# Transformer block with top-k attention, mLSTM branch, Strassen feed-forward and gated embedding

A Trainium2 kernel in Tile, and a series of changes to it. Each change is traced through the code, then its result is given.

The kernel processes 512 tokens of width 1024. It transposes `x` into `xH` and `xL`, scores keys with an indexer, keeps 128 keys per query through `choose`, and runs attention over eight (i, g) units while gate projections fill the tensor engine. An mLSTM cell, an output projection, a Strassen-Winograd feed-forward and a gated embedding follow, with two layer norms. Most products are three matmuls over high and low float32r parts, accumulated in eight PSUM banks split into `acc` (3), `aux` (1) and `misc` (4). SBUF pools open and close like stacks from the left and right, and the framework derives all semaphores and slot waits from the tile accesses in code order.

## The inputs

The reference program's inputs, by name, type and shape:

~~~text
x: float32 [1, 512, 1024]
p: float32 [1, 1, 512, 256]
positions: int32 [1, 512]
w_in: float32 [1, 1024, 5328]
conv_w: float32 [1, 4, 1024]
conv_b: float32 [1, 1024]
b_igate: float32 [1, 4]
b_fgate: float32 [1, 4]
ml_norm_g: float32 [1, 512]
w_up_a: float32 [1, 512, 1024]
w_up_b: float32 [1, 512, 1024]
w_out: float32 [1, 1024, 1024]
ln1_g: float32 [1, 1024]
ln1_b: float32 [1, 1024]
w_ff1: float32 [1, 1024, 4096]
w_ff2: float32 [1, 4096, 1024]
w_ple_gate: float32 [1, 1024, 1024]
w_ple_proj: float32 [1, 256, 1024]
ln2_g: float32 [1, 1024]
ln2_b: float32 [1, 1024]
~~~

## The kernel

This version passes the check below.

~~~python
from contextlib import ExitStack
import concourse.bass as bass
import concourse.tile as tile
from concourse import mybir
from concourse._compat import with_exitstack
F32 = mybir.dt.float32
F32R = mybir.dt.float32r
I32 = mybir.dt.int32
AF = mybir.ActivationFunctionType
OP = mybir.AluOpType
PSUM = bass.MemoryType.PSUM
P = 128
S = 512
D = 1024
NT = S // P
KD = D // P
HEADS = 8
HD = 64
ML_H = 4
ML_D = 128
DFF = 4096
PLE = 256
TOPK = 128
ALPHA = 2.0 ** 0.25
EPS = 1e-5
IDX_W = (8 ** -0.5) * (64 ** -0.5)
NEG_CAUSAL = -3.0e38
NEG_TAKEN = -3.3e38
MASKED = -1.0e30
C_AQ, C_AK, C_AV, C_IQ, C_IK, C_IW = 0, 512, 576, 640, 1152, 1216
C_MQ, C_MK, C_MV, C_MI, C_MF, C_MO, C_GA, C_GB = 1224, 1736, 2248, 2760, 2764, 2768, 3280, 4304
PI_LO = 3.1415925
TWO_PI = 6.283185307179586
C1 = 6.28125
C2 = 0.0019350051879882812
C3 = TWO_PI - C1 - C2
MAGIC = 12582912.0
INV_FREQ = (
    0x3f800000, 0x3f3ff911, 0x3f0ff59a, 0x3ed7e89b, 0x3ea1e89b, 0x3e72d423, 0x3e361887, 0x3e088d77,
    0x3dcccccd, 0x3d99940d, 0x3d6655c2, 0x3d2cba15, 0x3d0186e3, 0x3cc2434f, 0x3c91ad39, 0x3c5a7bf2,
    0x3c23d70a, 0x3bf5b9b0, 0x3bb8449c, 0x3b8a2e77, 0x3b4f3e38, 0x3b1b690d, 0x3ae91528, 0x3aaec98e,
    0x3a83126f, 0x3a44948c, 0x3a136a16, 0x39dd1725, 0x39a5cb60, 0x3978a815, 0x393a7753, 0x390bd472)
def f(ap):
    return ap.bitcast(F32)
@with_exitstack
def block_kernel(ctx: ExitStack, tc: tile.TileContext, t, out):
    nc = tc.nc
    te, ve, se, ge, sy = nc.tensor, nc.vector, nc.scalar, nc.gpsimd, nc.sync
    x_d = t["x"][0]
    p_d = t["p"][0, 0]
    w_in = t["w_in"][0]
    out_d = out[0]
    def pool(name, bufs=1, **kw):
        return tc.alloc_tile_pool(name=name, bufs=bufs, **kw)
    def open_pool(name, side=None, space=None, reuse="tile"):
        kw = {}
        if side:
            kw["side"] = side
        if space:
            kw["space"] = space
        cm = tc.tile_pool(name=name, bufs=1, reuse_waits=reuse, **kw)
        p = cm.__enter__()
        return p, (lambda: cm.__exit__(None, None, None))
    ps_pool, close_ps = open_pool("ps", space=PSUM)
    def acc(name):
        return ps_pool.tile([P, 512], F32, tag="acc", bufs=3, name=name)
    def aux(name):
        return ps_pool.tile([P, 512], F32, tag="aux", bufs=1, name=name)
    def misc(name):
        return ps_pool.tile([P, 512], F32, tag="misc", bufs=4, name=name)
    const, close_const = open_pool("const", side="left")
    gpool, close_g = open_pool("g", side="left")
    ypool, close_y = open_pool("y", side="left")
    xpool, close_x = open_pool("xT", side="left")
    wpool, close_w = open_pool("w1", side="left")
    rawpool, close_raw = open_pool("raw", side="right")
    big, close_big = open_pool("big", side="right")
    att, close_att = open_pool("att", side="right")
    def gtile(name, dtype=F32R):
        return gpool.tile([P, S], dtype, tag="g", bufs=16, name=name)
    def split(src, hi, lo, lo_eng=None):
        se.copy(hi, src)
        (lo_eng or ve).tensor_sub(lo, src, f(hi))
    def raw_tile(shape, name):
        return rawpool.tile(shape, F32, tag="wr", bufs=3, name=name)
    def load_w(src, a, b, name, lo_eng=None, pl=None, bufs=3):
        pl = pl or wpool
        raw = raw_tile([P, a, b], name + "r")
        if isinstance(src, list):
            c = 0
            for s_ in src:
                sy.dma_start(raw[:, :, c:c + s_.shape[-1]], s_)
                c += s_.shape[-1]
        else:
            sy.dma_start(raw, src)
        hi = pl.tile([P, a, b], F32R, tag="wh", bufs=bufs, name=name + "h")
        lo = pl.tile([P, a, b], F32R, tag="wl", bufs=bufs, name=name + "l")
        se.copy(hi, raw)
        (lo_eng or ge).tensor_sub(lo, raw, f(hi))
        return hi, lo
    def chunked(src):
        return src.rearrange("(k p) c -> p k c", p=P)
    def mm3(ps, sh, sl, mh, ml, first, last, **kw):
        te.matmul(ps, sh, mh, start=first, stop=False, **kw)
        te.matmul(ps, sh, ml, start=False, stop=False, **kw)
        te.matmul(ps, sl, mh, start=False, stop=last, **kw)
    def transpose4(dst, src, k0):
        for k in range(4):
            te.transpose(dst[:, k * P:(k + 1) * P], src[:, (k0 + k) * P:(k0 + k + 1) * P], ident)
    ident = const.tile([P, P], F32, name="ident")
    ge.memset(ident, 1.0)
    ge.affine_select(out=ident, in_=ident, compare_op=OP.is_equal, fill=0.0, base=0,
                     pattern=[[-1, P]], channel_multiplier=1)
    bias0 = const.tile([P, P], F32, name="bias0")
    ge.memset(bias0, 0.0)
    ge.affine_select(out=bias0, in_=bias0, compare_op=OP.is_ge, fill=MASKED, base=0,
                     pattern=[[-1, P]], channel_multiplier=1)
    idle = aux("idle")
    for _ in range(14):
        te.transpose(idle[:, 0:P], ident, ident)
    mhalf = const.tile([P, 8], F32, name="mhalf")
    ve.memset(mhalf, -0.5)
    yaHL = ypool.tile([P, 8, S], F32R, tag="y", name="yaHL")
    yaH, yaL = yaHL[:, 0:4], yaHL[:, 4:8]
    xH = xpool.tile([P, KD, S], F32R, name="xH")
    xL = xpool.tile([P, KD, S], F32R, name="xL")
    xrs = big.tile([P, NT, D], F32, tag="big", bufs=1, name="xrs")
    for i in range(NT):
        xr = xrs[:, i]
        sy.dma_start(xr, x_d[i * P:(i + 1) * P, :])
        for kk in range(2):
            ps = misc("xps")
            transpose4(ps, xr, kk * 4)
            v = ps.rearrange("p (k q) -> p k q", k=4)
            split(v, xH[:, kk * 4:kk * 4 + 4, i * P:(i + 1) * P], xL[:, kk * 4:kk * 4 + 4, i * P:(i + 1) * P])
    def swapped(ap, n):
        a = ap.ap
        return bass.AP(tensor=ap.tensor, offset=ap.offset + 32, ap=[list(a[0]), [64, n], [-32, 2], [1, 32]])
    def rope(ps, i, n, dst, eng):
        t1 = att.tile([P, n, 2, 32], F32, tag="t1", bufs=1, name="t1")
        t2 = att.tile([P, n, 2, 32], F32, tag="t2", bufs=2, name="t2")
        c = cosd[:, i].rearrange("p a b -> p (a b)")
        ve.tensor_mul(t1.rearrange("p n a b -> p n (a b)"), ps.rearrange("p (n d) -> p n d", n=n),
                      c[:, None, :].to_broadcast([P, n, 64]))
        ve.tensor_mul(t2, swapped(ps, n), sind[:, i][:, None].to_broadcast([P, n, 2, 32]))
        d0, d1 = dst[:, :, 0, :], dst[:, :, 1, :]
        eng.tensor_add(d0, t1.rearrange("p n a b -> p n (a b)"), t2.rearrange("p n a b -> p n (a b)"))
        se.copy(d1, d0)
    def form_a(cols, name, lo_eng=None, first=0):
        width = sum(c[1] for c in cols)
        banks = {i: (aux if i == 0 else acc)(name + str(i)) for i in range(first, NT)}
        for kk in range(4):
            rows = w_in[kk * 256:(kk + 1) * 256]
            wh, wl = load_w([chunked(rows[:, c0:c0 + n]) for c0, n in cols], 2, width, name + "w", lo_eng)
            for i in banks:
                for k in range(2):
                    kg = kk * 2 + k
                    mm3(banks[i][:, :width], xH[:, kg, i * P:(i + 1) * P], xL[:, kg, i * P:(i + 1) * P],
                        wh[:, k, :], wl[:, k, :], kg == 0, kg == KD - 1)
        return banks
    def stacks(src, n, name, tag, bufs):
        st = att.tile([P, n, P], F32R, tag=tag, bufs=bufs, name=name)
        for g in range(n // 4):
            ps = misc(name + "p")
            transpose4(ps, src.rearrange("p n a b -> p (n a b)"), g * 4)
            v = ps.rearrange("p (h q) -> p h q", h=4)
            o = st[:, g * 4:g * 4 + 4, :]
            se.copy(o, v)
            ve.tensor_sub(o[64:128], v[64:128], f(o[64:128]))
        return st
    kiH = att.tile([P, S], F32R, name="kiH")
    kiL = att.tile([P, S], F32R, name="kiL")
    kaH = att.tile([P, S], F32R, name="kaH")
    kaL = att.tile([P, S], F32R, name="kaL")
    vHL = att.tile([P, NT, P], F32R, name="vHL")
    vH0 = att.tile([P, NT, P], F32R, name="vH0")
    ge.memset(f(vH0), 0.0)
    wi = const.tile([P, NT, HEADS], F32, name="wi")
    b1 = form_a([(C_AK, 128), (C_IK, 72), (C_MI, 2 * ML_H)], "kv")
    ifp = xpool.tile([P, NT, P], F32, tag="grow", name="ifp")
    ge.memset(ifp, 0.0)
    for i in range(NT):
        se.copy(ifp[:, i, 0:64].rearrange("p (a b) -> p a b", a=2)[:, :, 0:ML_H],
                b1[i][:, 200:208].rearrange("p (a b) -> p a b", a=2))
    pos_i = const.tile([P, NT], I32, name="pos_i")
    sy.dma_start(pos_i, t["positions"][0].rearrange("(i p) -> p i", p=P))
    invf = const.tile([P, 32], F32, name="invf")
    sy.dma_start(invf, bass.AP(tensor=t["inv_freq"].tensor, offset=t["inv_freq"].offset, ap=[[0, P], [1, 32]]))
    cosd = const.tile([P, NT, 2, 32], F32, name="cosd")
    sind = const.tile([P, NT, 2, 32], F32, name="sind")
    pos_f = const.tile([P, NT], F32, name="pos_f")
    ve.tensor_copy(pos_f, pos_i)
    ang = att.tile([P, NT, 32], F32, tag="t1", bufs=1, name="ang")
    ve.tensor_mul(ang, pos_f[:, :, None].to_broadcast([P, NT, 32]), invf[:, None, :].to_broadcast([P, NT, 32]))
    for which in range(2):
        kq = att.tile([P, NT, 32], F32, tag="t2", bufs=2, name="kq")
        rr = att.tile([P, NT, 32], F32, tag="rl", bufs=2, name="rr")
        if which:
            ve.tensor_scalar(kq, ang, 1.0 / TWO_PI, 0.25, op0=OP.mult, op1=OP.add)
            ve.tensor_scalar(kq, kq, MAGIC, MAGIC, op0=OP.add, op1=OP.subtract)
        else:
            ve.tensor_scalar(kq, ang, 1.0 / TWO_PI, MAGIC, op0=OP.mult, op1=OP.add)
            ve.tensor_scalar(kq, kq, MAGIC, None, op0=OP.subtract)
        ve.scalar_tensor_tensor(rr, kq, -C1, ang, op0=OP.mult, op1=OP.add)
        ve.scalar_tensor_tensor(rr, kq, -C2, rr, op0=OP.mult, op1=OP.add)
        ve.scalar_tensor_tensor(rr, kq, -C3, rr, op0=OP.mult, op1=OP.add)
        if which:
            ve.tensor_scalar(rr, rr, TWO_PI / 4, None, op0=OP.add)
        ve.tensor_scalar(kq, rr, TWO_PI / 2, -TWO_PI, op0=OP.is_gt, op1=OP.mult)
        ve.tensor_add(rr, rr, kq)
        ve.tensor_scalar(kq, rr, -TWO_PI / 2, TWO_PI, op0=OP.is_lt, op1=OP.mult)
        ve.tensor_add(rr, rr, kq)
        ve.tensor_scalar(rr, rr, -PI_LO, PI_LO, op0=OP.max, op1=OP.min)
        if which:
            se.activation(cosd[:, :, 0, :], rr, AF.Sin)
            ve.tensor_copy(cosd[:, :, 1, :], cosd[:, :, 0, :])
        else:
            se.activation(sind[:, :, 1, :], rr, AF.Sin)
            ve.tensor_scalar(sind[:, :, 0, :], sind[:, :, 1, :], -1.0, None, op0=OP.mult)
    cw = const.tile([P, 4, 8], F32, name="cw")
    cb = const.tile([P, 8], F32, name="cb")
    cwr = att.tile([5, 1024], F32, tag="pr", bufs=3, name="cwr")
    sy.dma_start(cwr[0:4], t["conv_w"][0])
    sy.dma_start(cwr[4:5], t["conv_b"])
    pcw = misc("pcw")
    for c in range(8):
        te.transpose(pcw[:, c * 8:c * 8 + 5], cwr[:, c * P:(c + 1) * P], ident[:5, :5])
    pv = pcw[:, :64].rearrange("p (c j) -> p j c", j=8)
    ve.tensor_copy(cw, pv[:, 0:4, :])
    ve.tensor_copy(cb, pv[:, 4, :])
    for i in range(NT):
        ve.tensor_scalar(wi[:, i, :], b1[i][:, 192:200], IDX_W, None, op0=OP.mult)
        ps = misc("kp")
        for n, o in enumerate((128, 0)):
            k2 = att.tile([P, 1, 2, 64], F32, tag="k2", bufs=2, name="k2")
            rope(b1[i][:, o:o + 64], i, 1, k2, ve)
            te.transpose(ps[:, n * P:(n + 1) * P], k2.rearrange("p n a b -> p (n a b)"), ident)
        split(ps[:, 0:P], kiH[:, i * P:(i + 1) * P], kiL[:, i * P:(i + 1) * P])
        split(ps[:, P:2 * P], kaH[:, i * P:(i + 1) * P], kaL[:, i * P:(i + 1) * P])
        split(b1[i][:, 64:128], vHL[:, i, 0:64], vHL[:, i, 64:128])
        se.copy(vH0[:, i, 0:64], b1[i][:, 64:128])
    aqq = big.tile([P, 2, NT, S], F32, tag="big", bufs=1, name="aqq")
    aq = aqq[:, 0]
    q2s = [aqq[:, 1, 2 * j:2 * j + 2].rearrange("p a (h b c) -> p (a h) b c", b=2, c=64) for j in range(2)]
    biases = {0: bias0}
    scores = {}
    b3 = form_a([(C_IQ, 512)], "iq", first=1)
    for i in range(1, NT):
        n = (i + 1) * P
        q2 = q2s[i % 2]
        rope(b3[i], i, HEADS, q2, ve)
        st = stacks(q2, HEADS, "qi", "qs", 2)
        sc = att.tile([P, n], F32, name=f"sc{i}")
        for h in range(HEADS):
            ps = misc("lg")
            te.matmul(ps[:, :n], st[:, h, :], kiH[:, :n], start=True, stop=False)
            te.matmul(ps[:, :n], st[:, h, :], kiL[:, :n], start=False, stop=True)
            rl = att.tile([P, S], F32, tag="rl", bufs=2, name="rl")[:, :n]
            se.activation(rl, ps[:, :n], AF.Relu)
            if h == 0:
                ve.tensor_scalar(sc, rl, wi[:, i, h:h + 1], None, op0=OP.mult)
            else:
                ve.scalar_tensor_tensor(sc, rl, wi[:, i, h:h + 1], sc, op0=OP.mult, op1=OP.add)
        ge.affine_select(out=sc[:, i * P:], in_=sc[:, i * P:], compare_op=OP.is_ge, fill=NEG_CAUSAL, base=0,
                         pattern=[[-1, P]], channel_multiplier=1)
        scores[i] = sc
    def choose(i):
        sc = scores[i]
        for r in range(TOPK // 8):
            m8 = att.tile([P, 8], F32, tag="m8", bufs=4, name="m8")
            ve.max(m8, sc)
            ve.match_replace(out=sc, in_to_replace=m8, in_values=sc, imm_value=NEG_TAKEN)
        ve.tensor_scalar(sc, sc, NEG_TAKEN, MASKED, op0=OP.not_equal, op1=OP.mult)
        biases[i] = sc
    bi = const.tile([ML_H, 1], F32, name="bi")
    bf = const.tile([ML_H, 1], F32, name="bf")
    am = xpool.tile([ML_H, S], F32, name="am")
    amHL = xpool.tile([36, S], F32R, name="amHL")
    cols = xpool.tile([P, NT, 8], F32, name="cols")
    sel = xpool.tile([36, ML_H, P], F32R, name="sel")
    def row_gates():
        pif = acc("pif")
        for i in range(NT):
            te.transpose(pif[:, i * P:(i + 1) * P], ifp[:, i, :], ident)
        se.dma_start(bi, t["b_igate"][0][:, None])
        se.dma_start(bf, t["b_fgate"][0][:, None])
        zf = att.tile([ML_H, S], F32, tag="rl", bufs=2, name="zf")
        l1 = att.tile([ML_H, S], F32, tag="rl", bufs=2, name="l1")
        bb = att.tile([ML_H, S], F32, tag="t1", bufs=1, name="bb")
        ve.tensor_scalar(zf, pif[32:32 + ML_H], bf, None, op0=OP.add)
        ve.scalar_tensor_tensor(l1, zf, -1.0, zf, op0=OP.mult, op1=OP.max)
        se.activation(l1, l1, AF.Exp, scale=-1.0)
        se.activation(l1, l1, AF.Ln, bias=1.0)
        ve.scalar_tensor_tensor(zf, zf, 0.0, l1, op0=OP.min, op1=OP.subtract)
        ve.memset(l1, 0.0)
        ve.tensor_tensor_scan(bb, zf, l1, 0.0, op0=OP.add, op1=OP.add)
        ve.scalar_tensor_tensor(zf, pif[:ML_H], bi, bb, op0=OP.add, op1=OP.subtract)
        ve.tensor_tensor_scan(am, zf, l1, 0.0, op0=OP.max, op1=OP.max)
        ve.tensor_add(bb, bb, am)
        se.activation(bb, bb, AF.Exp, scale=-1.0)
        ve.tensor_scalar(am, am, -1.0, None, op0=OP.mult)
        ge.memset(f(amHL), 0.0)
        se.copy(amHL[0:ML_H], am)
        ve.tensor_sub(amHL[32:36], am, f(amHL[0:ML_H]))
        pc = misc("pc")
        for i in range(NT):
            te.transpose(pc[:, i * 8:i * 8 + 4], zf[:, i * P:(i + 1) * P], ident[:ML_H, :ML_H])
            te.transpose(pc[:, i * 8 + 4:i * 8 + 8], bb[:, i * P:(i + 1) * P], ident[:ML_H, :ML_H])
        ve.tensor_copy(cols, pc[:, :32].rearrange("p (i c) -> p i c", c=8))
        ge.memset(f(sel), 0.0)
        for base in (0, -32):
            ge.affine_select(out=sel, in_=f(sel), compare_op=OP.not_equal, fill=1.0, base=base,
                             pattern=[[-1, ML_H], [0, P]], channel_multiplier=1)
    gates = {}
    def gate(d, which):
        c0 = (C_GA, C_GB)[which] + d * P
        wh, wl = load_w(chunked(w_in[:, c0:c0 + P]), KD, P, "wg")
        pg = acc("pg")
        for k in range(KD):
            mm3(pg, wh[:, k, :], wl[:, k, :], xH[:, k, :], xL[:, k, :], k == 0, k == KD - 1)
        th = gtile("th", F32)
        se.activation(th, pg, AF.Tanh, scale=0.5)
        gates[d, which] = th
    dense = [(d, which) for d in range(KD) for which in range(2)]
    def scores_of(i, g):
        n = (i + 1) * P
        prs = []
        st8 = att.tile([P, 3, 4], F32, tag="st8", bufs=3, name="st8")
        for par in range(2):
            pr = att.tile([P, 2, S], F32, tag="pr", bufs=3, name="pr")
            for hh in range(2):
                h = g * 4 + hh * 2 + par
                c = par * 2 + hh
                ps = misc("sp")
                te.matmul(ps[:, :n], qs[i][:, h, :], kaH[:, :n], start=True, stop=False)
                te.matmul(ps[:, :n], qs[i][:, h, :], kaL[:, :n], start=False, stop=True)
                sm = att.tile([P, S], F32, tag="sm", bufs=2, name="sm")[:, :n]
                ve.tensor_tensor_reduce(out=sm, in0=ps[:, :n], in1=biases[i], op0=OP.add, op1=OP.min,
                                        scale=-0.125, scalar=3.0e38, accum_out=st8[:, 0, c:c + 1])
                se.activation(pr[:, hh, :n], sm, AF.Exp, bias=st8[:, 0, c:c + 1], scale=-1.0,
                              accum_out=st8[:, 1, c:c + 1])
            ve.reciprocal(st8[:, 2, par * 2:par * 2 + 2], st8[:, 1, par * 2:par * 2 + 2])
            for hh in range(2):
                c = par * 2 + hh
                se.activation(pr[:, hh, :n], pr[:, hh, :n], AF.Copy, scale=st8[:, 2, c:c + 1])
            prs.append(pr)
        return prs
    def values_of(i, g, prs):
        yps = aux("yps")
        for j in range(i + 1):
            ps = misc("ptp")
            for slot in range(4):
                te.transpose(ps[:, slot * P:(slot + 1) * P], prs[slot // 2][:, slot % 2, j * P:(j + 1) * P], ident)
            pH = att.tile([P, 4 * P], F32R, tag="ptH", bufs=2, name="ptH")
            pL = att.tile([P, 4 * P], F32R, tag="ptL", bufs=2, name="ptL")
            split(ps, pH, pL)
            te.matmul(yps, vHL[:, j], pH, start=j == 0, stop=False)
            te.matmul(yps, vH0[:, j], pL, start=False, stop=j == i)
        up_ = att.tile([64, 4 * P], F32, tag="sm", bufs=2, name="yup")
        ys = att.tile([P, 2, P], F32, tag="ysum", bufs=1, name="ysum")
        se.copy(up_, yps[64:128])
        for par in range(2):
            c = slice(par * 2 * P, (par + 1) * 2 * P)
            ve.tensor_add(ys[par * 64:(par + 1) * 64], yps[0:64, c].rearrange("p (a b) -> p a b", a=2),
                          up_[:, c].rearrange("p (a b) -> p a b", a=2))
        o = (slice(None), slice(2 * g, 2 * g + 2), slice(i * P, (i + 1) * P))
        split(ys, yaH[o], yaL[o], ve)
    units = [(i, g) for i in range(NT) for g in range(2)]
    todo = list(dense)
    b4 = form_a([(C_AQ, 512)], "aq")
    qs = []
    for _ in range(2):
        gate(*todo.pop(0))
    for i in range(NT):
        se.copy(aq[:, i, :], b4[i])
    def queries(i, eng=ge):
        q2 = q2s[i % 2]
        rope(aq[:, i, :], i, HEADS, q2, eng)
        qs.append(stacks(q2, HEADS, "qa", "qs", 2))
    def cell_inputs(half):
        if half == 0:
            va = big.tile([P, NT, ML_H, 2, 130], F32R, tag="big", bufs=1, name="va")
            ge.memset(f(va[:, :, :, 0, P:]), 1.0)
            ge.memset(f(va[:, :, :, 1, P:]), 0.0)
            cell.append(va)
        va = cell[0]
        banks = [acc("mv0"), acc("mv1")]
        c0 = C_MV + half * 256
        for kk in range(2):
            wh, wl = load_w(chunked(w_in[kk * 512:(kk + 1) * 512, c0:c0 + 256]), 4, 256, "mvw")
            for i in range(NT):
                for k in range(4):
                    kg = kk * 4 + k
                    mm3(banks[i // 2][:, i % 2 * 256:i % 2 * 256 + 256], xH[:, kg, i * P:(i + 1) * P], xL[:, kg, i * P:(i + 1) * P],
                        wh[:, k, :], wl[:, k, :], kg == 0 and i % 2 == 0, kg == KD - 1, skip_group_check=True)
            if kk == 0:
                yield
        for i in range(NT):
            split(banks[i // 2][:, i % 2 * 256:i % 2 * 256 + 256].rearrange("p (h c) -> p h c", h=2),
                  va[:, i, 2 * half:2 * half + 2, 0, 0:P], va[:, i, 2 * half:2 * half + 2, 1, 0:P])
        yield
    cell = []
    values = [step for half in range(2) for step in [cell_inputs(half)] * 2]
    def fill(n):
        for _ in range(n):
            if todo:
                gate(*todo.pop(0))
            elif values:
                next(values.pop(0))
    queries(0, ve)
    choose(1)
    prs = scores_of(*units[0])
    for n, (i, g) in enumerate(units):
        if g == 0 and i + 2 < NT:
            choose(i + 2)
        if g == 0 and i + 1 < NT:
            queries(i + 1)
        if n == 4:
            row_gates()
        if n + 1 < len(units):
            nxt = scores_of(*units[n + 1])
        fill(2)
        values_of(i, g, prs)
        prs = nxt
    fill(len(todo) + len(values))
    va = cell[0]
    close_att()
    ml, close_ml = open_pool("ml", side="right")
    og = ml.tile([P, NT, 512], F32, name="og")
    grow = xpool.tile([P, 512], F32, tag="grow", name="grow")
    gd = t["ml_norm_g"]
    sy.dma_start(grow, bass.AP(tensor=gd.tensor, offset=gd.offset, ap=[[0, P], [1, 512]]))
    def output_gate():
        b6 = form_a([(C_MO, 512)], "mo")
        for i in range(NT):
            se.activation(og[:, i, :], b6[i], AF.Tanh, scale=0.5)
        for i in range(NT):
            ve.scalar_tensor_tensor(og[:, i, :], og[:, i, :], 1.0, grow, op0=OP.add, op1=OP.mult)
    def conv_silu(c, name):
        wh, wl = load_w(chunked(w_in[:, C_MQ + c * P:C_MQ + (c + 1) * P]), KD, P, name)
        ps = acc(name + "c")
        for k in range(KD):
            mm3(ps, wh[:, k, :], wl[:, k, :], xH[:, k, :], xL[:, k, :], k == 0, k == KD - 1)
        a = ml.tile([P, S], F32, tag="cva", bufs=2, name="cva")
        se.activation(a, ps, AF.Identity, bias=cb[:, c:c + 1], scale=cw[:, 3, c:c + 1])
        for sh in range(1, 4):
            ve.scalar_tensor_tensor(a[:, sh:], ps[:, :S - sh], cw[:, 3 - sh, c:c + 1], a[:, sh:],
                                    op0=OP.mult, op1=OP.add)
        th = ml.tile([P, S], F32, tag="cvt", bufs=2, name="cvt")
        se.activation(th, a, AF.Tanh, scale=0.5)
        ve.scalar_tensor_tensor(a, th, 1.0, a, op0=OP.add, op1=OP.mult)
        hi = ml.tile([P, S], F32R, tag=name + "h", bufs=2, name=name + "h")
        lo = ml.tile([P, S], F32R, tag=name + "l", bufs=2, name=name + "l")
        split(a, hi, lo)
        return hi, lo
    def cell_weights(h, qk):
        (qh, ql), (kh, kl) = qk
        nab = aux("nab")
        te.matmul(nab, sel[:, h, :], amHL, start=True, stop=True)
        ws = []
        for j in range(NT):
            n = S - j * P
            ps = misc("st")
            mm3(ps[:, :n], kh[:, j * P:(j + 1) * P], kl[:, j * P:(j + 1) * P], qh[:, j * P:], ql[:, j * P:], True, True)
            e = ml.tile([P, S], F32, tag="e", bufs=4, name="e")[:, :n]
            se.activation(e, nab[:, j * P:], AF.Exp, bias=cols[:, j, h:h + 1])
            ge.affine_select(out=e[:, :P], in_=e[:, :P], compare_op=OP.is_ge, fill=0.0, base=0,
                             pattern=[[1, P]], channel_multiplier=-1)
            ve.scalar_tensor_tensor(e, ps[:, :n], 0.25 * ML_D ** -0.5, e, op0=OP.mult, op1=OP.mult)
            wh = ml.tile([P, n], F32R, tag=f"wH{j}", bufs=1, name="wH")
            wl = ml.tile([P, n], F32R, tag=f"wL{j}", bufs=1, name="wL")
            split(e, wh, wl)
            ws.append((wh, wl))
        return ws
    ybH, ybL = xH[:, 0:4], xL[:, 0:4]
    hns = {}
    def cell_values(h, ws):
        sm = ml.tile([P, NT, 8], F32, tag="smm", bufs=2, name="smm")
        mvv = ml.tile([P, NT, 2], F32, tag="mvv", bufs=2, name="mvv")
        hn = ml.tile([P, NT, 130], F32, tag="hn", bufs=4, name="hn")
        for i in range(NT):
            ps = misc("hp")[:, 0:260]
            for j in range(i + 1):
                o = (i - j) * P
                te.matmul(ps, ws[j][0][:, o:o + P], va[:, j, h], start=j == 0, stop=False)
                te.matmul(ps[:, 0:130], ws[j][1][:, o:o + P], va[:, j, h, 0], start=False, stop=j == i)
            se.copy(hn[:, i, :], ps[:, 130:260])
            ve.tensor_add(hn[:, i, :], ps[:, 0:130], hn[:, i, :])
            st6 = ml.tile([P, 6], F32, tag="st6", bufs=3, name="st6")
            ve.bn_stats(st6, hn[:, i, 0:P])
            ve.bn_aggr(mvv[:, i, :], st6)
        ve.scalar_tensor_tensor(sm[:, :, 1], hn[:, :, P], -1.0, hn[:, :, P], op0=OP.mult, op1=OP.max)
        ve.tensor_max(sm[:, :, 1], sm[:, :, 1], cols[:, :, 4 + h])
        ve.reciprocal(sm[:, :, 2], sm[:, :, 1])
        ve.tensor_mul(sm[:, :, 3], mvv[:, :, 1], sm[:, :, 2])
        ve.tensor_mul(sm[:, :, 3], sm[:, :, 3], sm[:, :, 2])
        ve.tensor_scalar(sm[:, :, 3], sm[:, :, 3], EPS, None, op0=OP.add)
        ge.tensor_tensor(out=sm[:, :, 4], in0=sm[:, :, 3], in1=mhalf[:, 0:NT], op=OP.pow)
        ve.tensor_mul(sm[:, :, 5], sm[:, :, 4], sm[:, :, 2])
        for i in range(NT):
            ve.tensor_scalar(hn[:, i, 0:P], hn[:, i, 0:P], mvv[:, i, 0:1], sm[:, i, 5:6], op0=OP.subtract, op1=OP.mult)
        hns[h] = hn
    def cell_out(h):
        hn = hns[h]
        ve.tensor_mul(hn[:, :, 0:P], hn[:, :, 0:P], og[:, :, h * P:(h + 1) * P])
        ps = misc("ybp")
        for i in range(NT):
            te.transpose(ps[:, i * P:(i + 1) * P], hn[:, i, 0:P], ident)
        ys = ml.tile([P, S], F32, tag="cvt", bufs=2, name="ybs")
        se.activation(ys, ps, AF.Copy, scale=0.5)
        split(ys, ybH[:, h], ybL[:, h])
    def up(d, which, yH, yL):
        uh, ul = load_w(chunked(t[("w_up_a", "w_up_b")[which]][0][:, d * P:(d + 1) * P]), 4, P, "wu")
        pu = acc("pu")
        for k in range(4):
            mm3(pu, uh[:, k, :], ul[:, k, :], yH[:, k, :], yL[:, k, :], k == 0, k == 3)
        m = gates[d, which]
        ve.scalar_tensor_tensor(m, m, 1.0, pu, op0=OP.add, op1=OP.mult)
    qk = [(conv_silu(0, "mq"), conv_silu(4, "mk"))]
    for h in range(ML_H):
        ws = cell_weights(h, qk[h])
        if h + 1 < ML_H:
            qk.append((conv_silu(h + 1, "mq"), conv_silu(h + 5, "mk")))
        else:
            output_gate()
        cell_values(h, ws)
    for d in range(4):
        up(d, 0, yaH, yaL)
    for h in range(3):
        cell_out(h)
    for d in range(4, KD):
        up(d, 0, yaH, yaL)
    cell_out(3)
    close_ml()
    close_big()
    w2, close_w2 = open_pool("w2", side="right")
    def load_half(src, k, hh, name, lo_eng=None, pl=None):
        return load_w(chunked(src[k * 256:(k + 1) * 256, hh * 512:(hh + 1) * 512]), 2, 512, name, lo_eng or ve, pl or w2, 4)
    mpool, close_m = open_pool("m", side="right")
    ms = []
    for d in range(KD):
        up(d, 1, ybH, ybL)
        m = mpool.tile([P, S], F32, tag="m", bufs=4, name="m")
        ve.tensor_add(m, gates[d, 0], gates[d, 1])
        mh, ml_ = gtile("mH"), gtile("mL")
        se.activation(mh, m, AF.Copy, scale=0.5)
        ve.scalar_tensor_tensor(ml_, m, 0.5, f(mh), op0=OP.mult, op1=OP.subtract)
        ms.append((mh, ml_))
    close_m()
    close_w()
    close_x()
    close_y()
    hpool, close_h = open_pool("h", side="left")
    r = hpool.tile([P, NT, D], F32, name="r")
    HB11, HB21, HB22, HT1, HT2, HT3, HT4 = range(7)
    hcH = hpool.tile([P, 7, 4, 256], F32R, tag="hcH", name="hcH")
    hcL = hpool.tile([P, 7, 4, 256], F32R, tag="hcL", name="hcL")
    hbp, close_hb = open_pool("hb", side="left")
    ln, close_ln = open_pool("ln", side="left")
    wb, close_wb = open_pool("wb", side="right")
    dpool, close_d = open_pool("scratch", space=bass.MemoryType.DRAM)
    def row(name, pl):
        a = t[name]
        tl = pl.tile([P, D], F32, name=name + "row")
        se.dma_start(tl, bass.AP(tensor=a.tensor, offset=a.offset, ap=[[0, P], [1, D]]))
        return tl
    g1, be1 = row("ln1_g", ln), row("ln1_b", ln)
    def layer_norm(pl, src, dst, g, b, done=None, pieces=2, cut=D):
        st = pl.tile([P, pieces, 6], F32, tag="lst", bufs=2, name="lst")
        n = D // pieces
        for q in range(pieces):
            ve.bn_stats(st[:, q, :], src[:, q * n:(q + 1) * n])
        ag = pl.tile([P, 6], F32, tag="lag", bufs=2, name="lag")
        ve.bn_aggr(ag[:, 0:2], st.rearrange("p a b -> p (a b)"))
        ve.tensor_scalar(ag[:, 2:3], ag[:, 1:2], EPS, None, op0=OP.add)
        ge.tensor_tensor(out=ag[:, 3:4], in0=ag[:, 2:3], in1=mhalf[:, 0:1], op=OP.pow)
        if cut < D:
            ve.tensor_scalar(ag[:, 4:5], ag[:, 0:1], -1.0, None, op0=OP.mult)
            ge.tensor_mul(ag[:, 5:6], ag[:, 4:5], ag[:, 3:4])
            c = slice(cut, D)
            se.activation(src[:, c], src[:, c], AF.Identity, bias=ag[:, 5:6], scale=ag[:, 3:4])
            ge.tensor_mul(src[:, c], src[:, c], g[:, c])
            ge.tensor_add(dst[:, c], src[:, c], b[:, c])
        for c in (slice(0, min(cut, 512)), slice(512, cut)):
            if c.stop > c.start:
                ve.scalar_tensor_tensor(src[:, c], src[:, c], ag[:, 0:1], g[:, c], op0=OP.subtract, op1=OP.mult)
                ve.scalar_tensor_tensor(dst[:, c], src[:, c], ag[:, 3:4], b[:, c], op0=OP.mult, op1=OP.add)
                if done:
                    done(c)
        if cut < D:
            if done:
                done(slice(cut, D))
    def half_product(ps, sh, sl, ws):
        for kk, (wh, wl) in enumerate(ws):
            for k in range(2):
                kg = kk * 2 + k
                mm3(ps, sh(kg), sl(kg), wh[:, k, :], wl[:, k, :], kg == 0, kg == 2 * len(ws) - 1)
    hb = [hbp.tile([P, 4, 256], F32, name=f"hb{kk}") for kk in range(2)]
    def h_factors(i):
        o = slice(i % 2 * P, i % 2 * P + P)
        def put(n, ps):
            split(ps.rearrange("p (k q) -> p k q", k=4), hcH[:, n, :, o], hcL[:, n, :, o])
        ps = [misc("hps0"), misc("hps1")]
        for kk in range(2):
            transpose4(ps[kk], r[:, i, :], kk * 4)
        if i < 2:
            for kk in range(2):
                se.copy(hb[kk][:, :, o], ps[kk].rearrange("p (k q) -> p k q", k=4))
                put((HB11, HB21)[kk], ps[kk])
            return
        b12 = ln.tile([P, 512], F32, tag="b12", bufs=1, name="b12")
        se.copy(b12, ps[0])
        put(HB22, ps[1])
        v = [p_.rearrange("p (k q) -> p k q", k=4) for p_ in ps]
        ve.tensor_sub(v[0], v[0], hb[0][:, :, o])
        ve.tensor_sub(ps[1], ps[1], b12)
        p2, p3 = misc("hps2"), misc("hps3")
        v2, v3 = (p_.rearrange("p (k q) -> p k q", k=4) for p_ in (p2, p3))
        ve.tensor_add(v2, v[1], hb[0][:, :, o])
        put(HT1, ps[0])
        put(HT3, ps[1])
        ve.tensor_sub(v3, hb[1][:, :, o], v2)
        put(HT2, p2)
        put(HT4, p3)
    pwd = dpool.tile([P, NT, D], F32, name="pwd")
    def ple_inputs():
        prw = raw_tile([P, NT, PLE], "prw")
        sy.dma_start(prw, p_d.rearrange("(i p) c -> p i c", p=P))
        pTH = w2.tile([P, 2, S], F32R, tag="wh", bufs=4, name="pTH")
        pTL = w2.tile([P, 2, S], F32R, tag="wl", bufs=4, name="pTL")
        for c in range(2):
            ps = (aux, acc)[c]("pps")
            for i in range(NT):
                te.transpose(ps[:, i * P:(i + 1) * P], prw[:, i, c * P:(c + 1) * P], ident)
            split(ps, pTH[:, c, :], pTL[:, c, :])
        wp = [load_half(t["w_ple_proj"][0], 0, hh, "wp") for hh in range(2)]
        return pTH, pTL, wp
    w_ff1, w_ff2 = t["w_ff1"][0], t["w_ff2"][0]
    ff1_rows = w_ff1.rearrange("(j h c p) f -> p j h c f", j=2, h=2, c=2, p=P)
    NP = DFF // P // 2
    def left_factors(q, half):
        raw = raw_tile([P, 2, 2, 256], "w1r")
        for j in range(2):
            sy.dma_start(raw[:, j], ff1_rows[:, j, half, :, q * 256:(q + 1) * 256])
        a11, a21, a12, a22 = (raw[:, j, :, i * P:(i + 1) * P] for j in range(2) for i in range(2))
        sums = W1S.tile([P, 4, 2, P], F32, tag="sums", bufs=2, name="sums")
        ge.tensor_add(sums[:, 0], a21, a22)
        ge.tensor_sub(sums[:, 2], a11, a21)
        ge.tensor_sub(sums[:, 1], sums[:, 0], a11)
        ge.tensor_sub(sums[:, 3], a12, sums[:, 1])
        hi = W1S.tile([P, 7, 2, P], F32R, tag="w1h", bufs=2, name="w1h")
        lo = W1S.tile([P, 7, 2, P], F32R, tag="w1l", bufs=2, name="w1l")
        for o, src in ((slice(0, 2), raw[:, :, :, 0:P]), (2, a22), (slice(3, 7), sums)):
            split(src, hi[:, o], lo[:, o])
        return hi, lo
    w_out = t["w_out"][0]
    wo = [[load_half(w_out, k, 0, "wo", (ve, ge)[k % 2]) for k in range(4)]]
    for i in range(NT):
        sy.dma_start(r[:, i, :], x_d[i * P:(i + 1) * P, :])
    wo.append([load_half(w_out, k, 1, "wo", ge, wb) for k in range(4)])
    def out_projection(i, hh):
        c, tok = slice(hh * 512, (hh + 1) * 512), slice(i * P, (i + 1) * P)
        ps = acc("po")
        half_product(ps, lambda d: ms[d][0][:, tok], lambda d: ms[d][1][:, tok], wo[hh])
        ve.scalar_tensor_tensor(r[:, i, c], r[:, i, c], ALPHA, ps, op0=OP.mult, op1=OP.add)
    def first_norm(i):
        layer_norm(ln, r[:, i, :], r[:, i, :], g1, be1, cut=(D, D, D, 512)[i])
    for i in range(NT - 1):
        out_projection(i, 0)
    for i in range(NT - 1):
        out_projection(i, 1)
        first_norm(i)
        if i > 0:
            h_factors(i - 1)
    out_projection(NT - 1, 1)
    close_wb()
    W1S, close_w1s = open_pool("w1s", side="right")
    factors = [left_factors(0, half) for half in range(2)]
    out_projection(NT - 1, 0)
    pTH, pTL, wp = ple_inputs()
    first_norm(NT - 1)
    h_factors(NT - 2)
    def ple_projection(i, hh):
        ps = acc("ppw")
        tok = slice(i * P, (i + 1) * P)
        half_product(ps, lambda k: pTH[:, k, tok], lambda k: pTL[:, k, tok], wp[hh:hh + 1])
        pws = gtile("pws", F32)
        se.copy(pws, ps)
        sy.dma_start(pwd[:, i, hh * 512:(hh + 1) * 512], pws)
    todo = [(i, hh) for hh in range(2) for i in range(NT)]
    for _ in range(4):
        ple_projection(*todo.pop(0))
    h_factors(NT - 1)
    for _ in range(2):
        ple_projection(*todo.pop(0))
    close_ln()
    fp, close_fp = open_pool("fp", side="left")
    A11, A12, A22, S1, S2, S3, S4 = range(7)
    def ff1(q):
        ws = factors if q == 0 else [left_factors(q, half) for half in range(2)]
        def product(ps, a, b, first=False):
            for half, (wh, wl) in enumerate(ws):
                for c in range(2):
                    k = half * 2 + c
                    mm3(ps, wh[:, a, c], wl[:, a, c], hcH[:, b, k], hcL[:, b, k], first and k == 0, k == 3, skip_group_check=True)
        a0 = aux("pf")[:, :256]
        a1, b0, b1 = (misc("pf")[:, :256] for _ in range(3))
        u = fp.tile([P, 4, 256], F32, tag="u", bufs=2, name="u")
        u2 = fp.tile([P, 256], F32, tag="u2", bufs=3, name="u2")
        product(a0, A11, HB11, first=True)
        m1 = fp.tile([P, 256], F32, tag="u2", bufs=3, name="m1")
        se.copy(m1, a0)
        product(a1, S2, HT2, first=True)
        ve.tensor_add(u2, a1, m1)
        product(b1, S3, HT3, first=True)
        ve.tensor_add(u[:, 3], b1, u2)
        product(b0, S1, HT1, first=True)
        ve.tensor_add(u[:, 3], b0, u[:, 3])
        product(a0, A12, HB21)
        se.activation(u[:, 0], a0, AF.Relu)
        product(b1, A22, HT4)
        ve.tensor_add(u[:, 2], b1, u2)
        product(b0, S4, HB22)
        ve.tensor_add(u[:, 1], b0, u2)
        se.activation(u[:, 1:4], u[:, 1:4], AF.Relu)
        ge.tensor_mul(u, u, u)
        fs = []
        for c in range(2):
            fH, fL = gtile("fH"), gtile("fL")
            split(u[:, 2 * c:2 * c + 2], fH.rearrange("p (a b) -> p a b", a=2), fL.rearrange("p (a b) -> p a b", a=2))
            fs.append((fH, fL))
        return fs
    def ff2(g, hh, fs):
        c = slice(hh * 512, (hh + 1) * 512)
        ws = [load_half(w_ff2, g * 2 + k, hh, "w2") for k in range(2)]
        for i in range(NT):
            tok = slice(i * P, (i + 1) * P)
            ps = acc("pf2")
            half_product(ps, lambda k: fs[k][0][:, tok], lambda k: fs[k][1][:, tok], ws)
            rs = r[:, i, c]
            if g == 0:
                ve.scalar_tensor_tensor(rs, rs, ALPHA, ps, op0=OP.mult, op1=OP.add)
            else:
                ve.tensor_add(rs, rs, ps)
    cur = ff1(0)
    for a in todo:
        ple_projection(*a)
    cur += ff1(1)
    for g in range(NP // 2):
        nxt = []
        for hh in range(2):
            if g + 1 < NP // 2:
                nxt += ff1(2 * g + 2 + hh)
            ff2(g, hh, cur)
        cur = nxt
    close_w1s()
    end, close_end = open_pool("end", side="right")
    pw = end.tile([P, NT, D], F32, name="pw")
    sy.dma_start(pw, pwd)
    g2, be2 = row("ln2_g", end), row("ln2_b", end)
    rH = hpool.tile([P, KD, S], F32R, tag="hcH", name="rH")
    rL = hpool.tile([P, KD, S], F32R, tag="hcL", name="rL")
    w_pg = t["w_ple_gate"][0]
    def gated(i, c, ps):
        th = fp.tile([P, S], F32, tag="u", bufs=2, name="th2")[:, :c.stop - c.start]
        se.activation(th, ps, AF.Tanh, scale=0.5)
        ve.scalar_tensor_tensor(pw[:, i, c], th, 1.0, pw[:, i, c], op0=OP.add, op1=OP.mult)
        ve.scalar_tensor_tensor(r[:, i, c], pw[:, i, c], 0.5, r[:, i, c], op0=OP.mult, op1=OP.add)
    for hh in range(2):
        c = slice(hh * 512, (hh + 1) * 512)
        wg = [load_half(w_pg, k, hh, "wpg") for k in range(4)]
        for i in range(NT):
            tok = slice(i * P, (i + 1) * P)
            if hh == 0:
                for kk in range(2):
                    ps = misc("rps")
                    transpose4(ps, r[:, i, :], kk * 4)
                    v = ps.rearrange("p (k q) -> p k q", k=4)
                    split(v, rH[:, kk * 4:kk * 4 + 4, tok], rL[:, kk * 4:kk * 4 + 4, tok])
            last = hh == 1 and i == NT - 1
            for q in range(2 if last else 1):
                n = 256 if last else 512
                ps = acc("pg2")[:, :n]
                half_product(ps, lambda k: rH[:, k, tok], lambda k: rL[:, k, tok],
                             [(wh[:, :, q * n:(q + 1) * n], wl[:, :, q * n:(q + 1) * n]) for wh, wl in wg])
                gated(i, slice(hh * 512 + q * n, hh * 512 + (q + 1) * n), ps)
            if hh:
                layer_norm(end, r[:, i, :], pw[:, i, :], g2, be2, lambda c: sy.dma_start(out_d[tok, c], pw[:, i, c]), 4 if last else 2, (D, 512, 512, D)[i])
    close_end()
    close_fp()
    close_hb()
    close_h()
    close_w2()
    close_raw()
    close_g()
    close_d()
    close_const()
    close_ps()
_INS = ["x", "p", "positions", "w_in", "conv_w", "conv_b", "b_igate", "b_fgate", "ml_norm_g", "w_up_a", "w_up_b",
        "w_out", "ln1_g", "ln1_b", "w_ff1", "w_ff2", "w_ple_gate", "w_ple_proj", "ln2_g", "ln2_b"]
def kernel(**inputs):
    import numpy as np
    import concourse.bacc as bacc
    from concourse.bass_utils import run_bass_kernel_spmd as run
    nc = bacc.Bacc("TRN2", target_bir_lowering=False, num_devices=1)
    arrays, t = {}, {}
    for name in _INS:
        arrays[f"in_{name}"] = np.ascontiguousarray(inputs[name])
    arrays["in_inv_freq"] = np.array(INV_FREQ, dtype=np.uint32).view(np.float32)
    for name in _INS + ["inv_freq"]:
        a = arrays[f"in_{name}"]
        t[name] = nc.dram_tensor(f"in_{name}", a.shape, mybir.dt.from_np(a.dtype), kind="ExternalInput").ap()
    out = nc.dram_tensor("out", (1, S, D), F32, kind="ExternalOutput").ap()
    with tile.TileContext(nc, schedule_with_timeline_sim=True) as tc:
        block_kernel(tc, t, out)
    r = run(nc, [arrays], core_ids=[0])
    return r.results[0]["out"]
~~~

## The check

Each version is built for the chip and then run in the instruction-level simulator with its race detector on. The run must end, and the outputs must be finite and agree with the reference within bounds. A version can fail by a data race (a PSUM bank conflict among them), a semaphore race, a deadlock, NaN or inf, wrong values, a read of memory that it has not written, or a refusal by the build. The simulator fills memory that was never written with NaN and refuses most reads of bytes that still belong to an earlier tile. Tile gives a tile its slot at its first write; tiles of one tag take their slots in the order in which the code first writes them, while other ready work may be reordered; a deadlock over slots is found when the kernel is built.

## Change 1, to the kernel above

~~~diff
--- before.py
+++ after.py
@@ -146,9 +146,8 @@
         d0, d1 = dst[:, :, 0, :], dst[:, :, 1, :]
         eng.tensor_add(d0, t1.rearrange("p n a b -> p n (a b)"), t2.rearrange("p n a b -> p n (a b)"))
         se.copy(d1, d0)
-    def form_a(cols, name, lo_eng=None, first=0):
+    def form_a_steps(banks, cols, name, lo_eng=None):
         width = sum(c[1] for c in cols)
-        banks = {i: (aux if i == 0 else acc)(name + str(i)) for i in range(first, NT)}
         for kk in range(4):
             rows = w_in[kk * 256:(kk + 1) * 256]
             wh, wl = load_w([chunked(rows[:, c0:c0 + n]) for c0, n in cols], 2, width, name + "w", lo_eng)
@@ -157,6 +156,11 @@
                     kg = kk * 2 + k
                     mm3(banks[i][:, :width], xH[:, kg, i * P:(i + 1) * P], xL[:, kg, i * P:(i + 1) * P],
                         wh[:, k, :], wl[:, k, :], kg == 0, kg == KD - 1)
+            yield
+    def form_a(cols, name, lo_eng=None, first=0):
+        banks = {i: (aux if i == 0 else acc)(name + str(i)) for i in range(first, NT)}
+        for _ in form_a_steps(banks, cols, name, lo_eng):
+            pass
         return banks
     def stacks(src, n, name, tag, bufs):
         st = att.tile([P, n, P], F32R, tag=tag, bufs=bufs, name=name)
@@ -419,11 +423,27 @@
             row_gates()
         if n + 1 < len(units):
             nxt = scores_of(*units[n + 1])
-        fill(2)
+        for _ in range((2, 2, 2, 2, 2, 2, 0, 0)[n]):
+            if todo:
+                gate(*todo.pop(0))
         values_of(i, g, prs)
+        for _ in range((1, 1, 0, 0, 0, 0, 0, 0)[n]):
+            if todo:
+                gate(*todo.pop(0))
+        if n == 6:
+            b5 = {i: (acc if i else misc)("mv" + str(i)) for i in range(NT)}
+            mv_steps = form_a_steps(b5, [(C_MV, 512)], "mv")
+        for _ in range((0, 0, 0, 0, 0, 0, 2, 2)[n]):
+            next(mv_steps, None)
         prs = nxt
-    fill(len(todo) + len(values))
-    va = cell[0]
+    assert not todo
+    va = big.tile([P, NT, ML_H, 2, 130], F32R, tag="big", bufs=1, name="va")
+    ge.memset(f(va[:, :, :, 0, P:]), 1.0)
+    ge.memset(f(va[:, :, :, 1, P:]), 0.0)
+    for _ in mv_steps:
+        pass
+    for i in range(NT):
+        split(b5[i].rearrange("p (h c) -> p h c", h=ML_H), va[:, i, :, 0, 0:P], va[:, i, :, 1, 0:P])
     close_att()
     ml, close_ml = open_pool("ml", side="right")
     og = ml.tile([P, NT, 512], F32, name="og")
@@ -811,7 +831,7 @@
         a = arrays[f"in_{name}"]
         t[name] = nc.dram_tensor(f"in_{name}", a.shape, mybir.dt.from_np(a.dtype), kind="ExternalInput").ap()
     out = nc.dram_tensor("out", (1, S, D), F32, kind="ExternalOutput").ap()
-    with tile.TileContext(nc, schedule_with_timeline_sim=True) as tc:
+    with tile.TileContext(nc) as tc:
         block_kernel(tc, t, out)
     r = run(nc, [arrays], core_ids=[0])
     return r.results[0]["out"]
~~~

The change replaces `cell_inputs` with a resumable `form_a_steps` that computes the `C_MV` projection into `b5` during the last two units, allocates `va` afterwards, and drops `schedule_with_timeline_sim=True`. Two things are to be checked: whether `values_of` and `scores_of` can proceed while `b5` holds three `acc` slots and one `misc` slot, and whether `aqq` is released before `va` takes the `big` slot.

`scores_of` takes `misc` banks, and `values_of` takes one `aux` bank plus `misc` banks; neither takes `acc`. The last `scores_of` call, for unit 7, stands at n == 6 ahead of `values_of` for unit 6, and `b5[0]` is written after both, so the `misc` order puts all their banks first. The second `pr` of unit 7 needs a slot that unit 6's transposes free, and those also precede `b5[0]`. Only `values_of` for unit 7 runs beside it, with three `misc` slots left and one `ptp` needed at a time. In `acc`, the 2 + 12 + 2 = 16 gates and `pif` come before `b5[1]`. This place holds.

`aqq` is reached through `aq` and `q2s`. `queries(3)`, called at n == 4, ends with the transposes in `stacks`, which need `misc` banks and a `qs` slot but nothing of `b5` or `va`. `aqq` is thus released by earlier code, the memsets of `va` get the `big` slot, and the four splits empty `b5` before `conv_silu` asks for `acc`.

Verdict: it passes the check.

Result: the version passed the check.

## Change 2, to the kernel above

~~~diff
--- before.py
+++ after.py
@@ -371,6 +371,7 @@
     qs = []
     for _ in range(2):
         gate(*todo.pop(0))
+    aq = att.tile([P, NT, S], F32, name="aq")
     for i in range(NT):
         se.copy(aq[:, i, :], b4[i])
     def queries(i, eng=ge):
~~~

The change gives `aq` its own `[P, NT, S]` tile in the `att` pool, so the copies from `b4` no longer write into `aqq[:, 0]`. Two things are to be checked: whether every later read through `queries` sees the new `aq` while `q2s` still uses `aqq`, and whether the enlarged `att` fits in SBUF beside all other pools open at that point.

`aq = att.tile([P, NT, S], F32, name="aq")` stands before `se.copy(aq[:, i, :], b4[i])`, and every call of `queries` stands after it. `queries` looks up `aq` when it is called, so `rope(aq[:, i, :], i, HEADS, q2, eng)` reads the new tile. `q2s` keeps its views of `aqq[:, 1]`. This place holds.

Per partition, `att` held in KiB: `pr` 12, `qs` 8, the four key tiles 8, `ptH` and `ptL` 8, `t1` and `t2` 6, `vHL` and `vH0` 4, `rl` 4, `sm` 4, the three `sc` tiles 4.5, `k2` 1, `ysum` 1, `m8` and `st8` 0.3. That is 60.8. The new tile adds 4 * 512 * 4 bytes, 8 KiB, giving 68.8.

Open beside it are `const` 3.6, `g` 32, `y` 16, `xT` 40.1, `w1` 24, `raw` 12 and `big` 16.25, the last set by `va`: 143.9. The Trainium skill's page "SBUF — State Buffer" gives about 208 KiB usable, which leaves 64.1. `att` cannot be placed, and the build stops there.

Verdict: the build refuses it.

Result: the version was refused by the build.

~~~text
ValueError: Not enough space for pool "att" with 68.8125 kb per partition, max_allocated=0 in MemoryType.SB. There was 63.90625 kb per partition left
  Pool allocated at kernel.py:62
  line 816, in kernel: block_kernel(tc, t, out)
  line 799, in block_kernel: close_ps()
  line 63, in <lambda>: return p, (lambda: cm.__exit__(None, None, None))
~~~

## Change 3, on top of change 1

This one passes the check and is taken as given; later changes start from it.

~~~diff
--- before.py
+++ after.py
@@ -381,36 +381,6 @@
         q2 = q2s[i % 2]
         rope(aq[:, i, :], i, HEADS, q2, eng)
         qs.append(stacks(q2, HEADS, "qa", "qs", 2))
-    def cell_inputs(half):
-        if half == 0:
-            va = big.tile([P, NT, ML_H, 2, 130], F32R, tag="big", bufs=1, name="va")
-            ge.memset(f(va[:, :, :, 0, P:]), 1.0)
-            ge.memset(f(va[:, :, :, 1, P:]), 0.0)
-            cell.append(va)
-        va = cell[0]
-        banks = [acc("mv0"), acc("mv1")]
-        c0 = C_MV + half * 256
-        for kk in range(2):
-            wh, wl = load_w(chunked(w_in[kk * 512:(kk + 1) * 512, c0:c0 + 256]), 4, 256, "mvw")
-            for i in range(NT):
-                for k in range(4):
-                    kg = kk * 4 + k
-                    mm3(banks[i // 2][:, i % 2 * 256:i % 2 * 256 + 256], xH[:, kg, i * P:(i + 1) * P], xL[:, kg, i * P:(i + 1) * P],
-                        wh[:, k, :], wl[:, k, :], kg == 0 and i % 2 == 0, kg == KD - 1, skip_group_check=True)
-            if kk == 0:
-                yield
-        for i in range(NT):
-            split(banks[i // 2][:, i % 2 * 256:i % 2 * 256 + 256].rearrange("p (h c) -> p h c", h=2),
-                  va[:, i, 2 * half:2 * half + 2, 0, 0:P], va[:, i, 2 * half:2 * half + 2, 1, 0:P])
-        yield
-    cell = []
-    values = [step for half in range(2) for step in [cell_inputs(half)] * 2]
-    def fill(n):
-        for _ in range(n):
-            if todo:
-                gate(*todo.pop(0))
-            elif values:
-                next(values.pop(0))
     queries(0, ve)
     choose(1)
     prs = scores_of(*units[0])
@@ -831,7 +801,7 @@
         a = arrays[f"in_{name}"]
         t[name] = nc.dram_tensor(f"in_{name}", a.shape, mybir.dt.from_np(a.dtype), kind="ExternalInput").ap()
     out = nc.dram_tensor("out", (1, S, D), F32, kind="ExternalOutput").ap()
-    with tile.TileContext(nc) as tc:
+    with tile.TileContext(nc, schedule_with_timeline_sim=True) as tc:
         block_kernel(tc, t, out)
     r = run(nc, [arrays], core_ids=[0])
     return r.results[0]["out"]
~~~

## Change 4, on top of change 3

~~~diff
--- before.py
+++ after.py
@@ -74,7 +74,6 @@
     xpool, close_x = open_pool("xT", side="left")
     wpool, close_w = open_pool("w1", side="left")
     rawpool, close_raw = open_pool("raw", side="right")
-    big, close_big = open_pool("big", side="right")
     att, close_att = open_pool("att", side="right")
     def gtile(name, dtype=F32R):
         return gpool.tile([P, S], dtype, tag="g", bufs=16, name=name)
@@ -124,9 +123,8 @@
     yaH, yaL = yaHL[:, 0:4], yaHL[:, 4:8]
     xH = xpool.tile([P, KD, S], F32R, name="xH")
     xL = xpool.tile([P, KD, S], F32R, name="xL")
-    xrs = big.tile([P, NT, D], F32, tag="big", bufs=1, name="xrs")
     for i in range(NT):
-        xr = xrs[:, i]
+        xr = att.tile([P, D], F32, tag=("q2", "pr")[i // 2], bufs=2 + i // 2, name="xr")
         sy.dma_start(xr, x_d[i * P:(i + 1) * P, :])
         for kk in range(2):
             ps = misc("xps")
@@ -243,15 +241,12 @@
         split(ps[:, P:2 * P], kaH[:, i * P:(i + 1) * P], kaL[:, i * P:(i + 1) * P])
         split(b1[i][:, 64:128], vHL[:, i, 0:64], vHL[:, i, 64:128])
         se.copy(vH0[:, i, 0:64], b1[i][:, 64:128])
-    aqq = big.tile([P, 2, NT, S], F32, tag="big", bufs=1, name="aqq")
-    aq = aqq[:, 0]
-    q2s = [aqq[:, 1, 2 * j:2 * j + 2].rearrange("p a (h b c) -> p (a h) b c", b=2, c=64) for j in range(2)]
     biases = {0: bias0}
     scores = {}
     b3 = form_a([(C_IQ, 512)], "iq", first=1)
     for i in range(1, NT):
         n = (i + 1) * P
-        q2 = q2s[i % 2]
+        q2 = att.tile([P, HEADS, 2, 64], F32, tag="q2", bufs=2, name="q2")
         rope(b3[i], i, HEADS, q2, ve)
         st = stacks(q2, HEADS, "qi", "qs", 2)
         sc = att.tile([P, n], F32, name=f"sc{i}")
@@ -375,10 +370,11 @@
     qs = []
     for _ in range(2):
         gate(*todo.pop(0))
+    aq = att.tile([P, NT, S], F32, name="aq")
     for i in range(NT):
         se.copy(aq[:, i, :], b4[i])
     def queries(i, eng=ge):
-        q2 = q2s[i % 2]
+        q2 = att.tile([P, HEADS, 2, 64], F32, tag="q2", bufs=2, name="q2")
         rope(aq[:, i, :], i, HEADS, q2, eng)
         qs.append(stacks(q2, HEADS, "qa", "qs", 2))
     queries(0, ve)
@@ -407,15 +403,15 @@
             next(mv_steps, None)
         prs = nxt
     assert not todo
-    va = big.tile([P, NT, ML_H, 2, 130], F32R, tag="big", bufs=1, name="va")
+    close_att()
+    ml, close_ml = open_pool("ml", side="right")
+    va = ml.tile([P, NT, ML_H, 2, 130], F32R, name="va")
     ge.memset(f(va[:, :, :, 0, P:]), 1.0)
     ge.memset(f(va[:, :, :, 1, P:]), 0.0)
     for _ in mv_steps:
         pass
     for i in range(NT):
         split(b5[i].rearrange("p (h c) -> p h c", h=ML_H), va[:, i, :, 0, 0:P], va[:, i, :, 1, 0:P])
-    close_att()
-    ml, close_ml = open_pool("ml", side="right")
     og = ml.tile([P, NT, 512], F32, name="og")
     grow = xpool.tile([P, 512], F32, tag="grow", name="grow")
     gd = t["ml_norm_g"]
@@ -522,7 +518,6 @@
         up(d, 0, yaH, yaL)
     cell_out(3)
     close_ml()
-    close_big()
     w2, close_w2 = open_pool("w2", side="right")
     def load_half(src, k, hh, name, lo_eng=None, pl=None):
         return load_w(chunked(src[k * 256:(k + 1) * 256, hh * 512:(hh + 1) * 512]), 2, 512, name, lo_eng or ve, pl or w2, 4)
@@ -801,7 +796,7 @@
         a = arrays[f"in_{name}"]
         t[name] = nc.dram_tensor(f"in_{name}", a.shape, mybir.dt.from_np(a.dtype), kind="ExternalInput").ap()
     out = nc.dram_tensor("out", (1, S, D), F32, kind="ExternalOutput").ap()
-    with tile.TileContext(nc, schedule_with_timeline_sim=True) as tc:
+    with tile.TileContext(nc) as tc:
         block_kernel(tc, t, out)
     r = run(nc, [arrays], core_ids=[0])
     return r.results[0]["out"]
~~~

The change removes the `big` pool, moving `xr`, `q2` and `aq` into `att` and `va` into `ml`, and drops `schedule_with_timeline_sim=True`. Two things are to be checked: whether `att` and `ml` with their added tiles fit in SBUF and the shared `q2` and `pr` slots rotate without deadlock, and whether `va` is written only after the `att` tiles beneath it are released.

Without `big`, the left pools and `raw` take 127.7 KiB of about 208 (the Trainium skill's page "SBUF — State Buffer"), leaving 80.3. `att` grows from 60.8 by two 4 KiB `q2` slots and 8 KiB for `aq`, to 76.8. `ml` with the 16.25 KiB `va` takes 74.8. Both fit.

In `q2`, the transposes of `xr`, and later those in `stacks`, finish each tile before the next but one is written. In `pr`, the `xr` tiles and `cwr` are done before attention. There, unit n+1's second tile waits for unit n's first, freed by the transposes in `values_of`. The `sp` banks ahead of their `ptp` banks are emptied into two `sm` slots by `tensor_tensor_reduce`, which needs no `pr`, so the transposes run.

`close_att()` precedes `ml`, and pools open with `reuse_waits=reuse`, default "tile", so the memsets of `va` wait for the `att` tiles beneath. The last of those belong to `values_of` for unit 7, which needs `aux` and `misc`. `b5` leaves three `misc` slots, so `att` drains, the splits write `va`, and `b5` is freed.

Verdict: it passes the check.

Result: the version passed the check.
